# Forgetting-attention value product moved to plain fp32 with two heads per PSUM bank, plus simpler token sums and memory scaling

A Trainium2 kernel in Tile, reviewed for correctness before it was run.

## The reference

~~~python
import math
import jax, jax.numpy as jnp
from jax import lax
import numpy as np
D_MODEL = 1024
BATCH = 1
SEQ = 1024
DEPTH = 1
CHUNK = 64
MEM_TOKENS = 256
SSM_WIDTH = D_MODEL // 2
SSM_GROUP_CH = 16
SSM_GROUPS = SSM_WIDTH // SSM_GROUP_CH
SSM_STATE = 64
FOX_WIDTH = D_MODEL - SSM_WIDTH
FOX_HEAD_DIM = 64
FOX_HEADS = FOX_WIDTH // FOX_HEAD_DIM
Q_BLOCK = 128
IN_PROJ_COLS = SSM_WIDTH + 3 * FOX_WIDTH + FOX_HEADS
XA_HEADS = 4
XA_HEAD_DIM = D_MODEL // XA_HEADS
FFN_HIDDEN = int(math.ceil(8 * D_MODEL / 3 / 256) * 256)
RMS_EPS = 1e-6
NEG_INF = -1e30
DT_MIN = 1e-3
DT_MAX = 1e-1
kernel_name = "hybrid_s5_fox_memxattn_block"
def rms_norm(x, g):
    xf = x.astype(jnp.float32)
    y = xf * lax.rsqrt(jnp.mean(xf * xf, axis=-1, keepdims=True) + RMS_EPS)
    return (y * g.astype(jnp.float32)).astype(x.dtype)
def s5_mixer(u, a_re, a_im, log_dt, b_re, b_im, c_re, c_im, d_skip, glu_w, glu_b):
    bsz, seq, _ = u.shape
    uf = u.astype(jnp.float32).reshape(bsz, seq, SSM_GROUPS, SSM_GROUP_CH)
    a = lax.complex(a_re.astype(jnp.float32), a_im.astype(jnp.float32))
    dt = jnp.exp(log_dt.astype(jnp.float32))[:, None]
    a_bar = jnp.exp(a * dt)
    b = lax.complex(b_re.astype(jnp.float32), b_im.astype(jnp.float32))
    b_bar = ((a_bar - 1.0) / a)[..., None] * b
    bu = jnp.einsum('bsgi,gni->bsgn', uf.astype(jnp.complex64), b_bar)
    a_seq = jnp.broadcast_to(a_bar, bu.shape)
    def combine(left, right):
        a_l, x_l = left
        a_r, x_r = right
        return a_l * a_r, a_r * x_l + x_r
    _, states = lax.associative_scan(combine, (a_seq, bu), axis=1)
    c = lax.complex(c_re.astype(jnp.float32), c_im.astype(jnp.float32))
    y = jnp.real(jnp.einsum('bsgn,gin->bsgi', states, c))
    y = y + d_skip.astype(jnp.float32).reshape(SSM_GROUPS, SSM_GROUP_CH) * uf
    y = y.reshape(bsz, seq, SSM_WIDTH)
    g = jax.nn.gelu(y)
    out = g * jax.nn.sigmoid(g @ glu_w.astype(jnp.float32) + glu_b.astype(jnp.float32))
    return out.astype(u.dtype)
def forgetting_attention(q, k, v, f_logit):
    bsz, seq, heads, hd = q.shape
    scale = 1.0 / math.sqrt(hd)
    cum_log_f = jnp.cumsum(jax.nn.log_sigmoid(f_logit.astype(jnp.float32)), axis=1)
    cum_log_f = jnp.transpose(cum_log_f, (0, 2, 1))
    outs = []
    for blk in range(seq // Q_BLOCK):
        q0 = blk * Q_BLOCK
        k_end = q0 + Q_BLOCK
        qb = q[:, q0:k_end]
        kb = k[:, :k_end]
        vb = v[:, :k_end]
        s = jnp.einsum('bqhd,bkhd->bhqk', qb, kb).astype(jnp.float32) * scale
        bias = cum_log_f[:, :, q0:k_end, None] - cum_log_f[:, :, None, :k_end]
        q_pos = q0 + jnp.arange(Q_BLOCK)
        k_pos = jnp.arange(k_end)
        mask = q_pos[:, None] >= k_pos[None, :]
        s = jnp.where(mask, s + bias, NEG_INF)
        p = jax.nn.softmax(s, axis=-1)
        outs.append(jnp.einsum('bhqk,bkhd->bqhd', p.astype(v.dtype), vb))
    return jnp.concatenate(outs, axis=1)
def memory_cross_attention(h, mem_n, wq, wkv, wo):
    bsz, seq, _ = h.shape
    m = mem_n.shape[1]
    q = (h @ wq).reshape(bsz, seq, XA_HEADS, XA_HEAD_DIM)
    kv = mem_n @ wkv
    k = kv[..., :D_MODEL].reshape(bsz, m, XA_HEADS, XA_HEAD_DIM)
    v = kv[..., D_MODEL:].reshape(bsz, m, XA_HEADS, XA_HEAD_DIM)
    s = jnp.einsum('bqhd,bmhd->bhqm', q, k).astype(jnp.float32) / math.sqrt(XA_HEAD_DIM)
    p = jax.nn.softmax(s, axis=-1)
    o = jnp.einsum('bhqm,bmhd->bqhd', p.astype(v.dtype), v).reshape(bsz, seq, D_MODEL)
    return o @ wo
def swiglu(h, w_gate, w_up, w_down):
    return (jax.nn.silu(h @ w_gate) * (h @ w_up)) @ w_down
def setup_inputs(seed: int = 0) -> dict:
    key = jax.random.key(seed)
    ks = jax.random.split(key, 40)
    f32 = jnp.float32
    def dense(k, fan_in, shape):
        return jax.random.normal(k, shape, f32) * fan_in ** -0.5
    def gain(k, n):
        return jnp.ones((n,), f32) + 0.02 * jax.random.normal(k, (n,), f32)
    n_idx = jnp.arange(SSM_STATE, dtype=f32)
    a_re = -0.5 + 0.01 * jax.random.normal(ks[4], (SSM_GROUPS, SSM_STATE), f32)
    a_im = math.pi * n_idx[None, :] + 0.01 * jax.random.normal(ks[5], (SSM_GROUPS, SSM_STATE), f32)
    log_dt = jax.random.uniform(ks[6], (SSM_GROUPS,), f32, math.log(DT_MIN), math.log(DT_MAX))
    b_scale = (2.0 * SSM_GROUP_CH) ** -0.5
    c_scale = (2.0 * SSM_STATE) ** -0.5
    return {
        "x": jax.random.normal(ks[0], (BATCH, SEQ, D_MODEL), f32),
        "mem": jax.random.normal(ks[1], (BATCH, MEM_TOKENS, D_MODEL), f32),
        "mix_pre_g": gain(ks[2], D_MODEL),
        "w_in": dense(ks[3], D_MODEL, (D_MODEL, IN_PROJ_COLS)),
        "ssm_a_re": a_re,
        "ssm_a_im": a_im,
        "ssm_log_dt": log_dt,
        "ssm_b_re": jax.random.normal(ks[7], (SSM_GROUPS, SSM_STATE, SSM_GROUP_CH), f32) * b_scale,
        "ssm_b_im": jax.random.normal(ks[8], (SSM_GROUPS, SSM_STATE, SSM_GROUP_CH), f32) * b_scale,
        "ssm_c_re": jax.random.normal(ks[9], (SSM_GROUPS, SSM_GROUP_CH, SSM_STATE), f32) * c_scale,
        "ssm_c_im": jax.random.normal(ks[10], (SSM_GROUPS, SSM_GROUP_CH, SSM_STATE), f32) * c_scale,
        "ssm_d": jax.random.normal(ks[11], (SSM_WIDTH,), f32),
        "ssm_glu_w": dense(ks[12], SSM_WIDTH, (SSM_WIDTH, SSM_WIDTH)),
        "ssm_glu_b": 0.01 * jax.random.normal(ks[13], (SSM_WIDTH,), f32),
        "fox_f_bias": jax.random.uniform(ks[14], (FOX_HEADS,), f32, 1.0, 4.0),
        "ssm_out_g": gain(ks[15], SSM_WIDTH),
        "fox_out_g": gain(ks[16], FOX_WIDTH),
        "w_out": dense(ks[17], D_MODEL, (D_MODEL, D_MODEL)),
        "mix_post_g": gain(ks[18], D_MODEL),
        "xa_pre_g": gain(ks[19], D_MODEL),
        "mem_g": gain(ks[20], D_MODEL),
        "xa_wq": dense(ks[21], D_MODEL, (D_MODEL, D_MODEL)),
        "xa_wkv": dense(ks[22], D_MODEL, (D_MODEL, 2 * D_MODEL)),
        "xa_wo": dense(ks[23], D_MODEL, (D_MODEL, D_MODEL)),
        "xa_post_g": gain(ks[24], D_MODEL),
        "ffn_pre_g": gain(ks[25], D_MODEL),
        "w_gate": dense(ks[26], D_MODEL, (D_MODEL, FFN_HIDDEN)),
        "w_up": dense(ks[27], D_MODEL, (D_MODEL, FFN_HIDDEN)),
        "w_down": dense(ks[28], FFN_HIDDEN, (FFN_HIDDEN, D_MODEL)),
        "ffn_post_g": gain(ks[29], D_MODEL),
    }
def reference(x, mem, mix_pre_g, w_in, ssm_a_re, ssm_a_im, ssm_log_dt, ssm_b_re, ssm_b_im,
              ssm_c_re, ssm_c_im, ssm_d, ssm_glu_w, ssm_glu_b, fox_f_bias, ssm_out_g, fox_out_g,
              w_out, mix_post_g, xa_pre_g, mem_g, xa_wq, xa_wkv, xa_wo, xa_post_g,
              ffn_pre_g, w_gate, w_up, w_down, ffn_post_g):
    bsz, seq, _ = x.shape
    mem_n = rms_norm(mem, mem_g)
    for _layer in range(DEPTH):
        h = rms_norm(x, mix_pre_g)
        proj = h @ w_in
        o0 = SSM_WIDTH
        u = proj[..., :o0]
        q = proj[..., o0:o0 + FOX_WIDTH].reshape(bsz, seq, FOX_HEADS, FOX_HEAD_DIM)
        k = proj[..., o0 + FOX_WIDTH:o0 + 2 * FOX_WIDTH].reshape(bsz, seq, FOX_HEADS, FOX_HEAD_DIM)
        v = proj[..., o0 + 2 * FOX_WIDTH:o0 + 3 * FOX_WIDTH].reshape(bsz, seq, FOX_HEADS, FOX_HEAD_DIM)
        f_logit = proj[..., o0 + 3 * FOX_WIDTH:] + fox_f_bias
        y_ssm = s5_mixer(u, ssm_a_re, ssm_a_im, ssm_log_dt, ssm_b_re, ssm_b_im,
                         ssm_c_re, ssm_c_im, ssm_d, ssm_glu_w, ssm_glu_b)
        y_fox = forgetting_attention(q, k, v, f_logit).reshape(bsz, seq, FOX_WIDTH)
        y_mix = jnp.concatenate([rms_norm(y_ssm, ssm_out_g), rms_norm(y_fox, fox_out_g)], axis=-1)
        x = x + rms_norm(y_mix @ w_out, mix_post_g)
        h = rms_norm(x, xa_pre_g)
        x = x + rms_norm(memory_cross_attention(h, mem_n, xa_wq, xa_wkv, xa_wo), xa_post_g)
        h = rms_norm(x, ffn_pre_g)
        x = x + rms_norm(swiglu(h, w_gate, w_up, w_down), ffn_post_g)
    return x
_drawn_inputs = setup_inputs
def setup_inputs(seed=0):
    import zlib
    import numpy as np
    out = dict(_drawn_inputs(seed))
    spreads = {}
    factors = {'mix_pre_g': 2.737,
     'ssm_a_re': 64.0,
     'ssm_glu_b': 8.0,
     'ssm_out_g': 5.457,
     'fox_out_g': 5.034,
     'mix_post_g': 3.697,
     'xa_pre_g': 4.335,
     'mem_g': 3.072,
     'xa_post_g': 13.452,
     'ffn_pre_g': 10.933,
     'ffn_post_g': 24.232}
    for name, (base, spread) in spreads.items():
        noise = np.random.default_rng([zlib.crc32(name.encode()), seed]).standard_normal(out[name].shape)
        drawn = base * np.exp(spread * noise) if base else spread * noise
        out[name] = __import__('jax').numpy.asarray(drawn.astype(out[name].dtype))
    for name, factor in factors.items():
        out[name] = (out[name] * factor).astype(out[name].dtype)
    return out
~~~

## The kernel before

This version passed the check below.

Parts that the change does not touch are left out, as marked.

~~~python
from contextlib import ExitStack
import concourse.bass as bass
import concourse.tile as tile
from concourse import mybir
from concourse.masks import make_identity
from concourse._compat import with_exitstack
F32 = mybir.dt.float32
F32R = mybir.dt.float32r
BF16 = mybir.dt.bfloat16
AF = mybir.ActivationFunctionType
ALU = mybir.AluOpType
PSUM = bass.MemoryType.PSUM
DRAM = bass.MemoryType.DRAM
P = 128
S = 1024
D = 1024
KT = D // P
NT = S // P
EPS = 1e-6
NEG = -1e30
NH = 8
NG = 32
NP = NG // 2
L = 8
NC = S // L
XH = 4
NF = 22
TWO_PI = 6.283185307179586
C1 = 6.28125
C2 = TWO_PI - C1
MAGIC = 12582912.0
POOL_T = (1, 3, 5)
RATE = 1.02
HP = 16 * (L - 1)
V1_AT = (2, 1, 1, 1, 1)
HID = ("11", "12", "22", "S1", "S2", "S3", "S4")
EVB = 13
OPB = 10
def bc(ap, axis, n):
    ap = ap.unsqueeze(axis)
    shape = list(ap.shape)
# ... lines 42 to 44 left out
def layer(ctx: ExitStack, tc: tile.TileContext, a, out):
    nc = tc.nc
    dve, act, pool, pe, sp = nc.vector, nc.scalar, nc.gpsimd, nc.tensor, nc.sync
    const = ctx.enter_context(tc.tile_pool(name="const", bufs=1))
    small = ctx.enter_context(tc.tile_pool(name="small", bufs=3))
    slabp = ctx.enter_context(tc.tile_pool(name="slabp", bufs=16))
    front = ctx.enter_context(ExitStack())
    t4 = front.enter_context(tc.tile_pool(name="t4", bufs=1))
    rawp = front.enter_context(tc.tile_pool(name="rawp", bufs=2))
    whlp = front.enter_context(tc.tile_pool(name="whlp", bufs=3))
    psg = ctx.enter_context(tc.tile_pool(name="psg", bufs=4, space=PSUM))
    two = ctx.enter_context(ExitStack())
    pss = two.enter_context(tc.tile_pool(name="pss", bufs=2, space=PSUM))
    dram = ctx.enter_context(tc.tile_pool(name="dram", bufs=1, space=DRAM))
    def slab(shape, dt=F32R):
        return slabp.tile(shape, dt, name="slab", tag="slab")
    def whl(shape, dt=F32R):
        return whlp.tile(shape, dt, name="whl", tag="whl")
    def raw(shape):
        return rawp.tile(shape, F32, name="raw", tag="raw")
    def g_ps(shape):
        return psg.tile(shape, F32, name="g", tag="g")
    def s_ps(shape):
        return pss.tile(shape, F32, name="s", tag="s")
    def sm(n, name):
        return small.tile([P, n], F32, name=name, tag=name)
    ident = const.tile([P, P], F32, name="ident")
    make_identity(nc, ident)
    identb = const.tile([P, P], BF16, name="identb")
    dve.tensor_copy(identb, ident)
    ones = const.tile([P, 1], F32, name="ones")
    dve.memset(ones, 1.0)
    epsc = const.tile([P, 2], F32, name="epsc")
    for i in range(2):
        dve.memset(epsc[:, i:i + 1], (EPS, 4 * EPS)[i])
    maskb = const.tile([P, P], BF16, name="maskb")
# ... lines 81 to 83 left out
    gains = const.tile([P, 5, KT], F32, name="gains")
# ... lines 85 to 87 left out
    glub = const.tile([P, 4], F32, name="glub")
    sp.dma_start(out=glub, in_=a["glu_b"])
    dve.tensor_scalar(out=glub, in0=glub, scalar1=0.5, scalar2=None, op0=ALU.mult)
    r_s = const.tile([P, NT], F32, name="r_s")
    r_f = const.tile([P, NT], F32, name="r_f")
    fb = const.tile([8, 1], F32, name="fb")
    sp.dma_start(out=fb, in_=a["f_bias"])
    def split(hi, lo, src, mul=None, lo_eng=None):
        first = act.activation(out=hi, in_=src, func=AF.Copy, scale=1.0 if mul is None else mul)
        if mul is None:
            (lo_eng or dve).tensor_tensor(out=lo, in0=src, in1=hi.bitcast(F32), op=ALU.subtract)
        else:
            dve.scalar_tensor_tensor(out=lo, in0=src, scalar=mul, in1=hi.bitcast(F32),
                                     op0=ALU.mult, op1=ALU.subtract)
        return first
    def mm3(ps, lh, ll, rh, rl, first, last):
        pe.matmul(ps, lh, rh, start=first, stop=False)
        pe.matmul(ps, lh, rl, start=False, stop=False)
        pe.matmul(ps, ll, rh, start=False, stop=last)
    def rsqrt_mean(r, ss, n, eps=EPS, ahead=None):
        w = r.shape[1]
# ... lines 109 to 111 left out
        else:
# ... lines 113 to 115 left out
            dve.tensor_scalar(out=half, in0=bias, scalar1=-0.5, scalar2=None, op0=ALU.mult)
        act.activation(out=y, in_=ss, func=AF.Ln, scale=1.0 / n, bias=bias)
        last = act.activation(out=y, in_=y, func=AF.Exp, scale=-0.5)
        dve.tensor_scalar(out=v, in0=ss, scalar1=-0.5 / n, scalar2=half, op0=ALU.mult, op1=ALU.add)
        if w == 1:
# ... lines 121 to 126 left out
    boost = 5000
    stA, stB, stC = pool, sp, pool
    def tables(name):
        tc.keep_in_program_order(act.preload_act_table_set(name))
    def load_w(src, shape, first=0, stage=None):
        w = tt(stage, [P, D]) if stage else raw([P, D])
        hl = whl([P, 2, D])
        if not first:
            sp.dma_start(out=w, in_=src)
        for cs in (slice(0, first), slice(first, D)):
            if cs.start < cs.stop:
                if first:
                    sp.dma_start(out=w[:, cs], in_=src[:, cs])
                with tc.high_priority(offset=boost):
                    split(hl[:, 0, cs], hl[:, 1, cs], w[:, cs])
        v = hl.rearrange("p t (a b) -> p t a b", b=shape)
        return v[:, 0], v[:, 1]
    def row_bcast(r, n):
        rb = t2t([P, n * P]) if n == 2 else tt("d", [P, n * P])
        ps = (s_ps if n > 4 else g_ps)([P, n * P])
        for j in range(n):
            pe.transpose(ps[:, j * P:(j + 1) * P], r[:, j:j + 1].broadcast_to([P, P]), ident)
        for j in range(0, n, 4):
            cs = slice(j * P, min(j + 4, n) * P)
            act.activation(out=rb[:, cs], in_=ps[:, cs], func=AF.Copy)
        return rb
    qk_d = dram.tile([8, P, S], F32, name="qk_d")
    v_d = dram.tile([NT, P, 2 * 512], F32, name="v_d")
    h_d = dram.tile([16, NG, HP + P], F32, name="h_d")
    T_d = dram.tile([2, P, 16 * P], F32, name="T_d")
    nc_d = dram.tile([NH, S], F32, name="nc_d")
    t1_d = dram.tile([L, NC, D], F32, name="t1_d")
    kv_d = dram.tile([16, P, 256], F32, name="kv_d")
    x1_d = dram.tile([NT, P, D], F32, name="x1_d")
    x2_d = dram.tile([NT, P, D], F32, name="x2_d")
    t_d = dram.tile([8, P, 4, 512], F32, name="t_d")
    hs_d = dram.tile([len(HID), NF // 2, P, 512], F32, name="hs_d")
    wt_d = dram.tile([NF // 2, P, 2, 2, 512], F32, name="wt_d")
    wd_d = dram.tile([2, 2, NF // 2, P, 512], F32, name="wd_d")
    BUFS = {"a": 2, "b": 2, "c": 3, "d": 1, "e": 1, "t2": 3, "yt": 2}
    def tt(tag, shape=None, dt=F32):
        return t4.tile(shape or [P, S], dt, name=tag, tag=tag, bufs=BUFS[tag])
    def t2t(shape, dt=F32):
        return tt("t2", shape, dt)
    def x_fetch(xts, k, n=1):
        x2t = slab([P, 2, S], F32) if k % 2 == 0 else xts[-1][0]
        xts.append((x2t, x2t[:, k % 2]))
        for cs in (slice(i * S // n, (i + 1) * S // n) for i in range(n)):
            sp.dma_start(out=xts[k][1][:, cs], in_=a["xT"][k * P:(k + 1) * P, cs])
    def x_split(xts, xs, k, n=1):
        for cs in (slice(i * S // n, (i + 1) * S // n) for i in range(n)):
            hi = split(xs[0][k][:, cs], xs[1][k][:, cs], xts[k][1][:, cs], g_mix[:, k:k + 1])
        return hi
    def x_square(xts, acc, k):
        if k == 0:
            act.activation(out=acc, in_=xts[k][1], func=AF.Square)
        else:
            sq = tt("b")
            act.activation(out=sq, in_=xts[k][1], func=AF.Square)
            dve.tensor_tensor(out=acc, in0=acc, in1=sq, op=ALU.add)
    def by_chunk(x):
        return x.rearrange("p (c j) -> p j c", j=L)
    def x_stats(acc):
        r = const.tile([P, L], F32, name="r_x")
        ps = s_ps([P, L])
        for j in range(L):
            pe.matmul(ps[:, j:j + 1], acc[:, j * P:(j + 1) * P], ones[:, 0:1], start=True, stop=True)
        rsqrt_mean(r, ps, D)
        return r, row_bcast(r, L)
    def token_sums(sv, sq, first, p0=0, p1=P):
        n = sv.shape[1]
        ps = g_ps([P, n])
        for j in range(n):
            pe.matmul(ps[:, j:j + 1], sq[:, j * P:(j + 1) * P], ones[p0:p1, 0:1], start=True, stop=True)
        if first:
            dve.tensor_copy(sv, ps)
        else:
            dve.tensor_tensor(out=sv, in0=ps, in1=sv, op=ALU.add)
    def proj_tile(w, xH, xL, evac, ahead=False):
        halves = []
        for h in range(2):
            hs = slice(h * 512, (h + 1) * 512)
            ps = g_ps([P, 512])
            for k in range(KT):
                mm3(ps, w[0][:, k], w[1][:, k], xH[k][:, hs], xL[k][:, hs], k == 0, k == KT - 1)
            halves.append((h, hs, ps))
            if ahead:
                if h == 0:
                    continue
                yield
            with tc.high_priority(offset=boost):
                while halves:
                    evac(*halves.pop(0))
            yield
    def u_load(k):
        w = raw([P, 512])
        sp.dma_start(out=w, in_=a["w_u"][k])
        hl = whl([P, 2, 512])
        split(hl[:, 0], hl[:, 1], w)
        return hl
    def u_part(banks, k, w, xh, xl):
        for j, ps in enumerate(banks):
            mm3(ps, xh[:, j * P:(j + 1) * P], xl[:, j * P:(j + 1) * P], w[:, 0], w[:, 1], k == 0, k == KT - 1)
    def u_keep(us, banks):
        for j, ps in enumerate(banks):
            p = ps.rearrange("c (g i) -> c g i", i=16)
            act.activation(out=us[0][:, :, L - 1 - j], in_=p[:, 0:16], func=AF.Copy)
            done = dve.tensor_copy(us[1][:, :, L - 1 - j], p[:, 16:32])
            if j == 3:
                last = done
        return us, last
    def u_scale(us, r):
        for j in range(L):
            a_, b_ = (u[:, :, L - 1 - j] for u in us)
            act.activation(out=a_, in_=a_, func=AF.Copy, scale=r[:, j:j + 1])
            dve.tensor_scalar(out=b_, in0=b_, scalar1=r[:, j:j + 1], scalar2=None, op0=ALU.mult)
    def qk_tile(i, xH, xL, rb, ahead=False):
        o = tt("a")
        def evac(h, hs, ps):
            dve.scalar_tensor_tensor(out=by_chunk(o)[:, 4 * h:4 * h + 4], in0=ps.rearrange("p (j c) -> p j c", j=4),
                                     scalar=-0.125 if i < 4 else 1.0,
                                     in1=rb[0][:, hs].rearrange("p (j c) -> p j c", j=4), op0=ALU.mult, op1=ALU.mult)
        yield from proj_tile(load_w(a["w_f"][i], P), xH, xL, evac, ahead)
        stA.dma_start(out=qk_d[i], in_=o)
    def v_tiles(c, xH, xL, r):
        def evac(ps, r, j, vf, vo):
            act.activation(out=vf, in_=ps, func=AF.Copy, scale=r[:, j:j + 1])
            split(vo[:, :, 0], vo[:, :, 1], vf.rearrange("p (h d) -> p h d", d=64))
        if c == 0:
            ws = load_vf()
            ftok = tt("yt", [P, NT, NH])
            gate.append(ftok)
        else:
            ws = [load_w(a["w_v"][2 * c + kk], 256) for kk in range(2)]
        n = 256 + (NH if c == 0 else 0)
        for j in range(NT):
            ts = slice(j * P, (j + 1) * P)
            ps = g_ps([P, n])
            for k in range(KT):
                wh, wl = ws[k // 4]
                mm3(ps, xH[k][:, ts], xL[k][:, ts], wh[:, k % 4], wl[:, k % 4], k == 0, k == KT - 1)
            vf = t2t([P, 256])
            if c == 0:
                vo = t2t([P, 4, 2, 64], F32R)
            else:
                if j % 2 == 0:
                    pair = tt("a", [P, 2, 4, 2, 64], F32R)
                vo = pair[:, j % 2]
            with tc.high_priority(offset=boost):
                evac(ps[:, 0:256], r, j, vf, vo)
                if c == 0:
                    act.activation(out=ftok[:, j], in_=ps[:, 256:n], func=AF.Copy, scale=r[:, j:j + 1])
            stA.dma_start(out=v_d.rearrange("t (c j) d -> j (t c) d", j=L)[j, :, c * 512:c * 512 + 512], in_=vo.rearrange("p h t d -> p (h t d)").bitcast(F32))
            yield
    def load_vf():
        ws = []
        wg = raw([P, KT, NH])
        sp.dma_start(out=wg, in_=a["w_g"])
        for kk in range(2):
            w = raw([P, 4, 256])
            sp.dma_start(out=w.rearrange("p a b -> p (a b)"), in_=a["w_v"][kk])
            hl = whl([P, 2, 4, 256 + NH])
            with tc.high_priority(offset=boost):
                split(hl[:, 0, :, 0:256], hl[:, 1, :, 0:256], w)
                split(hl[:, 0, :, 256:], hl[:, 1, :, 256:], wg[:, 4 * kk:4 * kk + 4])
            ws.append((hl[:, 0], hl[:, 1]))
        return ws
    def f_gate(ftok):
        ps = s_ps([P, S])[0:NH]
        for j in range(NT):
            pe.transpose(ps[:, j * P:(j + 1) * P], ftok[:, j], ident)
        f, fl = ps, tt("a", [NH, S])
        dve.tensor_scalar(out=f, in0=ps, scalar1=fb, scalar2=None, op0=ALU.add)
        f = f.rearrange("p (j c) -> p c j", j=L)
        fc = fl.rearrange("p (c j) -> p c j", j=L)
        act.activation(out=fc, in_=f, func=AF.Abs)
        act.activation(out=fl, in_=fl, func=AF.Exp, scale=-1.0)
        act.activation(out=fl, in_=fl, func=AF.Ln, bias=1.0)
        dve.scalar_tensor_tensor(out=fc, in0=f, scalar=0.0, in1=fc, op0=ALU.min, op1=ALU.subtract)
        dve.tensor_tensor_scan(out=fl, data0=fl, data1=fl, initial=0.0, op0=ALU.add, op1=ALU.min)
        stA.dma_start(out=nc_d, in_=fl)
    def cmul(o_re, o_im, x_re, x_im, y_re, y_im, t):
        dve.tensor_tensor(out=t[0], in0=x_re, in1=y_re, op=ALU.mult)
# ... lines 310 to 314 left out
    def ssm():
# ... lines 316 to 326 left out
        AW = sp3[:, 0:288].rearrange("p (k t q) -> p k t q", t=2, q=16)
        AP = sp3[:, 288:672].rearrange("p (k t q) -> p k t q", t=2, q=16)
        AR = sp3[:, 672:928].rearrange("p (k t q) -> p k t q", t=2, q=16)
# ... lines 330 to 393 left out
        BR, BI = bc(Bre, 2, L), bc(Bim, 2, L)
# ... lines 395 to 414 left out
        U = [slab([P, 16, NC], F32) for _ in range(2)]
# ... lines 416 to 424 left out
        V = [slab([P, NP, NC], F32) for _ in range(2)]
# ... lines 426 to 442 left out
        def outputs():
# ... lines 444 to 449 left out
            for hf in range(2):
                c_re, c_im = (slab([P, 8, 9, 16], F32) for _ in range(2))
                for qh in range(2):
# ... lines 453 to 455 left out
                    CR, CI = bc(cre[:, qs], 2, 9), bc(cim[:, qs], 2, 9)
# ... lines 457 to 549 left out
        SS = [slab([P, 16, NC], F32) for _ in range(2)]
        for hf in range(2):
            Sv = SS[hf].rearrange("p (q g) (k s) -> p q g k s", g=2, s=16)
            qs = slice(hf * 8, hf * 8 + 8)
            for g2 in range(2):
                r_ = slice(g2 * 64, g2 * 64 + 64)
                act.activation(out=Sv[0:64, :, g2, 0], in_=cr[r_, qs], func=AF.Copy)
                act.activation(out=Sv[64:128, :, g2, 0], in_=ci[r_, qs], func=AF.Copy)
            C_ = [bc(c[:, qs], 2, 7) for c in (cr, ci)]
            A_ = [bc(AP[:, 1:8, t, qs].rearrange("p k q -> p q k"), 3, 16) for t in range(2)]
            for ri in range(2):
# ... lines 561 to 566 left out
                for g2 in range(2):
                    act.activation(out=Sv[ri * 64:ri * 64 + 64, :, g2, 1:8], in_=t_[g2 * 64:g2 * 64 + 64], func=AF.Copy)
                yield
        T = [slab([P, 16, P], F32) for _ in range(2)]
# ... lines 571 to 575 left out
    def ssm_out():
        U, T, SS, mo = ssm_made
        for s_ in range(2):
            go = slab([P, 2, L, P], F32)
            with tc.high_priority(offset=boost):
                for b in range(4):
                    ps = g_ps([P, 4, NC])
                    for g in range(4):
                        pe.matmul(ps[:, g], U[s_][:, 4 * b + g], T[s_][:, 4 * b + g], start=True, stop=False)
                        pe.matmul(ps[:, g], SS[s_][:, 4 * b + g], mo[s_][:, 4 * b + g], start=False, stop=True)
                    act.activation(out=go[:, b // 2].rearrange("c j (g i) -> c g j i", i=16)[:, 4 * (b % 2):4 * (b % 2) + 4],
                                   in_=ps.rearrange("c g (j i) -> c g j i", i=16), func=AF.Gelu_apprx_tanh)
            yield
            for ft in range(2):
                hl = slab([P, 2, S])
                for b in range(2):
                    tp = g_ps([P, 4, NC])
                    for j in range(4):
                        pe.transpose(tp[:, j], go[:, ft, 4 * b + j], ident)
                    cs = slice(512 * b, 512 * b + 512)
                    split(hl[:, 0, cs], hl[:, 1, cs], tp.rearrange("p j c -> p (j c)"))
                gl.append(hl)
                yield
    def glu(ys):
        gw = []
        for i in range(2):
            w = raw([P, 2, 512])
            sp.dma_start(out=w, in_=a["glu_w"][i])
            hl = whl([P, 2, 2, 512])
            split(hl[:, 0], hl[:, 1], w)
            gw.append(hl)
        sv = const.tile([P, NT], F32, name="sv_s")
        sq, sums = tt("d"), []
        for ct in range(4):
            cs = slice(ct * P, (ct + 1) * P)
            hl = slab([P, 2, S])
            for h in range(2):
                hs = slice(h * 512, h * 512 + 512)
                ps = g_ps([P, 512])
                for k in range(4):
                    w = gw[k // 2]
                    mm3(ps, w[:, 0, k % 2, cs], w[:, 1, k % 2, cs], gl[k][:, 0, hs], gl[k][:, 1, hs], k == 0, k == 3)
                th, y = t2t([P, 512]), t2t([P, 512])
                act.activation(out=th, in_=ps, func=AF.Tanh, scale=0.5, bias=glub[:, ct:ct + 1])
                dve.tensor_tensor(out=y, in0=gl[ct][:, 0, hs].bitcast(F32), in1=gl[ct][:, 1, hs].bitcast(F32), op=ALU.add)
                dve.scalar_tensor_tensor(out=y, in0=th, scalar=1.0, in1=y, op0=ALU.add, op1=ALU.mult)
                split(hl[:, 0, hs], hl[:, 1, hs], y, g_out[:, ct:ct + 1])
                while sums:
                    token_sums(*sums.pop())
                act.activation(out=sq[:, hs], in_=y, func=AF.Square)
                sums.append((sv[:, 4 * h:4 * h + 4], sq[:, hs], ct == 0))
                if h == 1:
                    ys.append(hl)
                yield
        token_sums(*sums.pop())
        ys_stat.append(sv)
    def glu_stats():
        sv, = ys_stat
        tables("natural_log_exp_and_others")
        rsqrt_mean(r_s, sv, 512, 4 * EPS)
    def fox(yf):
        heads, units, pts = {}, {}, {}
        sv = const.tile([P, NT], F32, name="sv_f")
        def prepare(h):
            r0 = (h % 2) * 64
            qs = tt("a", [P, S], F32R)
            ka = slab([P, 2, S])
            ncb = tt("b")
            sp.dma_start(out=ncb, in_=nc_d[h:h + 1, :].broadcast_to([P, S]))
            heads[h] = (qs, ka, ncb)
            eng = dve if h < 2 else pool
            for hf in range(2):
                hs = slice(hf * 512, hf * 512 + 512)
                qk = tt("d" if h == 0 and hf else "e", [P, 2, 512])
                qd, kd = qk[:, 0], qk[:, 1]
                for rr in (0, 64):
                    sp.dma_start(out=qd[rr:rr + 64], in_=qk_d[h // 2, r0:r0 + 64, hs])
                    sp.dma_start(out=kd[rr:rr + 64], in_=qk_d[4 + h // 2, r0:r0 + 64, hs])
                yield
                with behind():
                    act.activation(out=qs[:, hs], in_=qd, func=AF.Copy)
                    eng.tensor_tensor(out=qs[64:128, hs], in0=qd[64:128], in1=qs[64:128, hs].bitcast(F32),
                                      op=ALU.subtract)
                    split(ka[:, 0, hs], ka[:, 1, hs], kd, lo_eng=eng)
        last = []
        def behind():
            return tc.issue_after(last[-1].ins) if last else ExitStack()
        def scores(h, t):
# ... lines 664 to 666 left out
            qt = qs[:, t * P:(t + 1) * P]
            for c0 in range(0, ke, 512):
                c1 = min(ke, c0 + 512)
                dg = c1 == ke
                pe.matmul(ps[:, c0:c1], qt, ka[:, 0, c0:c1], start=True, stop=False)
                pe.matmul(ps[:, c0:c1], qt, ka[:, 1, c0:c1], start=False, stop=not dg)
                if dg:
                    pe.matmul(ps[:, ke - P:ke], identb, maskb, start=False, stop=True)
            sc = tt("c")
            nlr = sm(3, "nlr")
            nm, l, rl = (nlr[:, i:i + 1] for i in range(3))
            dve.tensor_tensor_reduce(out=sc[:, :ke], in0=ps[:, :ke], in1=ncb[:, :ke], scale=1.0,
                                     scalar=3e38, op0=ALU.add, op1=ALU.min, accum_out=nm)
            last.append(act.activation(out=sc[:, :ke], in_=sc[:, :ke], func=AF.Exp, scale=-1.0, bias=nm, accum_out=l))
            dve.reciprocal(out=rl, in_=l)
            if t in POOL_T and h > 1:
                pool.tensor_tensor(out=sc[:, :ke], in0=sc[:, :ke], in1=rl.broadcast_to([P, ke]), op=ALU.mult)
            else:
                dve.tensor_scalar(out=sc[:, :ke], in0=sc[:, :ke], scalar1=rl, scalar2=None, op0=ALU.mult)
            units[h, t] = sc
        def turn(h, t):
            tt = t % 2
            if tt == 0:
                pts[h, t // 2] = slab([P, 8, 256]), slab([P, 8, 256])
            pth, ptl = pts[h, t // 2]
            sc = units.pop((h, t))
            for k0 in range(0, t + 1, 4):
                n = min(4, t + 1 - k0)
                tp = g_ps([P, 4, P])
                for k in range(n):
                    pe.transpose(tp[:, k], sc[:, (k0 + k) * P:(k0 + k + 1) * P], ident)
                split(pth[:, k0:k0 + n, tt * P:(tt + 1) * P], ptl[:, k0:k0 + n, tt * P:(tt + 1) * P], tp[:, :n])
        def values(h, qc):
            r0 = (h % 2) * 64
            pth, ptl = pts[h, qc]
            yp = g_ps([P, 256])
            nk = 2 * qc + 2
            for k in range(nk):
                w = vs[h // 2][:, k, h % 2]
                c0 = P if k == nk - 1 else 0
                pe.matmul(yp[:, c0:], w, pth[:, k, c0:], start=k == 0, stop=False)
                pe.matmul(yp[:, c0:], w, ptl[:, k, c0:], start=False, stop=k == nk - 1)
            ft, qs_ = h // 2, slice(qc * 256, qc * 256 + 256)
            if h % 2 == 0 and qc == 0:
                yf.append(slab([P, 2, S]))
            w = tt("yt", [P, 256])
            y, sq = w[r0:r0 + 64], w[64 - r0:P - r0]
            act.activation(out=w[0:64], in_=yp[64:P], func=AF.Copy)
            dve.tensor_tensor(out=y, in0=yp[0:64], in1=w[0:64], op=ALU.add)
            split(yf[ft][r0:r0 + 64, 0, qs_], yf[ft][r0:r0 + 64, 1, qs_], y, g_out[r0:r0 + 64, 4 + ft:5 + ft])
            if h < HA:
                act.activation(out=sq, in_=y, func=AF.Square)
                later.append((sv[:, 2 * qc:2 * qc + 2], sq, h == 0, 64 - r0, P - r0))
                return
            if h == HA and qc == 0:
                sums.append(tt("d"))
            total = sums[0][64 - r0:P - r0, qs_]
            if h < HA + 2:
                act.activation(out=total, in_=y, func=AF.Square)
            else:
                act.activation(out=sq, in_=y, func=AF.Square)
                pool.tensor_tensor(out=total, in0=total, in1=sq, op=ALU.add)
        def load_v(hp):
            v = slab([P, NT, 2, P])
            sp.dma_start(out=v.rearrange("p j h d -> p j (h d)").bitcast(F32),
                         in_=v_d[:, :, hp * 256:hp * 256 + 256].rearrange("j p c -> p j c"))
            vs[hp] = v
        seq = [(h, t) for h in range(NH) for t in range(NT)]
        HA, sums = 2, []
        lag = 2
        vs = {}
        drain(prepare(0))
        load_v(0)
        later = []
        for n in range(-lag, len(seq) + 1):
            if n + lag < len(seq):
                h, t = seq[n + lag]
                scores(h, t)
                if t == 1 and h + 1 < NH:
                    nxt = prepare(h + 1)
                if t % 2 and h + 1 < NH:
                    step(nxt)
                if t == 5 and h % 2 and h + 1 < NH:
                    load_v(h // 2 + 1)
            if 0 <= n < len(seq):
                h, t = seq[n]
                turn(h, t)
            yield
            if 0 < n:
                h, t = seq[n - 1]
                if t % 2:
                    values(h, t // 2)
                    if len(later) > 1 or h >= HA and later:
                        token_sums(*later.pop(0))
        while later:
            token_sums(*later.pop(0))
        token_sums(sv, sums[0], False)
        rsqrt_mean(r_f, sv, 512)
    def out_ssm(ys):
        for cc in range(4):
            wh, wl = load_w(a["w_out_s"][cc], 256)
            for j0 in range(0, NT, 2):
                o = t2t([P, 2, 256])
                for j in range(j0, j0 + 2):
                    ts = slice(j * P, (j + 1) * P)
                    ps = g_ps([P, 256])
                    for k in range(4):
                        mm3(ps, ys[k][:, 0, ts], ys[k][:, 1, ts], wh[:, k], wl[:, k], k == 0, k == 3)
                    act.activation(out=o[:, j - j0], in_=ps, func=AF.Copy, scale=r_s[:, j:j + 1])
                    if j == j0:
                        yield
                stB.dma_start(out=t1_d.rearrange("j c d -> c j d")[:, j0:j0 + 2, cc * 256:cc * 256 + 256], in_=o)
                yield
    def drain(*gens):
        gens = [g for g in gens if g is not None]
        while gens:
            for g in list(gens):
                try:
# ... lines 785 to 787 left out
    def step(g, n=1):
        for _ in range(n):
            if next(g, "end") == "end":
                return
    ys, yf, gl, ys_stat, r_mem, gate, ssm_made = [], [], [], [], [], [], []
    def mem_stats():
        ss = const.tile([P, 2], F32, name="ss_mem")
        for j in range(2):
            m = raw([P, D])
            sp.dma_start(out=m, in_=a["mem"][j * P:(j + 1) * P, :])
            act.activation(out=m, in_=m, func=AF.Square, accum_out=ss[:, j:j + 1])
        r = const.tile([P, 2], F32, name="r_mem")
        rsqrt_mean(r, ss, D)
        return r
    def in_proj():
        r_mem.append(mem_stats())
        yield from k4
        for i in range(1, 4):
            yield from qk_tile(i + 4, xH, xL, rb)
        for n, _ in enumerate(v_tiles(0, xH, xL, r_x)):
            if n % 2:
                yield
        f_gate(gate[0])
        for i in range(4):
            yield from qk_tile(i, xH, xL, rb)
        drain(gs)
        go = ssm_out()
# ... lines 815 to 818 left out
    def paced(main, *side):
        for n, _ in enumerate(main):
            for gen, first, rate in side:
                if n >= first:
                    step(gen, int((n + 1 - first) * rate) - int((n - first) * rate))
    with tc.high_priority(offset=4 * boost):
        tables("exp_and_others")
    gs = ssm()
    step(gs)
    with tc.high_priority(offset=boost):
        xts = []
        x_fetch(xts, 0, 2)
        xs = [[slab([P, 2, S]) for _ in range(KT // 2)] for _ in range(2)]
        xH, xL = ([x[k // 2][:, k % 2] for k in range(KT)] for x in xs)
        acc_x = tt("d")
# ... lines 834 to 838 left out
        for k in range(1, KT):
            x_fetch(xts, k)
            ws.append(u_load(k))
            x_split(xts, (xH, xL), k)
            u_part(banks, k, ws[k], xH[k], xL[k])
            x_square(xts, acc_x, k - 1)
        x_square(xts, acc_x, KT - 1)
        us = [slab([P, 16, L, 16], F32) for _ in range(2)]
        for t in us:
            dve.memset(t[:, 0, 0, 0:1], 0.0)
        u_c, kept = u_keep(us, banks)
        step(gs)
        with tc.issue_after(kept.ins):
            step(gs, 2)
        rb = []
        k4 = qk_tile(4, xH, xL, rb, ahead=True)
        step(k4)
        r_x, row = x_stats(acc_x)
        rb.append(row)
        u_scale(u_c, r_x)
    v1 = v_tiles(1, xH, xL, r_x)
    pace = [3] * 4 + [2] * 8 + [0] * 8 + [1]
    for n, _ in enumerate(in_proj()):
        step(gs, pace[n] if n < len(pace) else 0)
    tables("exp_and_others")
    def gain_row(i, tag):
        g = tt(tag)
        sp.dma_start(out=g, in_=a["post_g"][i:i + 1, :].broadcast_to([P, D]))
        return g
    def mem_load(r, out):
        rb = row_bcast(r, 2)
        yield
        mh, ml = slab([P, KT, 256]), slab([P, KT, 256])
        for k in range(0, KT, 4):
            m = raw([P, 4, 256])
            sp.dma_start(out=m, in_=a["memT"].rearrange("(k p) m -> p k m", p=P)[:, k:k + 4])
            dve.tensor_tensor(out=m, in0=m, in1=bc(rb, 1, 4), op=ALU.mult)
            for kk in range(4):
                split(mh[:, k + kk], ml[:, k + kk], m[:, kk], g_mem[:, k + kk:k + kk + 1])
                if kk % 2:
                    yield
        out.extend((mh, ml))
    def mem_tile(i, mh, ml):
        wh, wl = load_w(a["wkv"][i], P)
        ps = g_ps([P, 256])
        for k in range(KT):
            mm3(ps, wh[:, k], wl[:, k], mh[:, k], ml[:, k], k == 0, k == KT - 1)
        o = t2t([P, 256])
        act.activation(out=o, in_=ps, func=AF.Copy)
        stB.dma_start(out=kv_d[i], in_=o)
    def fillers():
# ... lines 890 to 903 left out
    def build_a(c):
        for t in range(2):
            Ah[c, t], Al[c, t] = slab([P, 4, 512]), slab([P, 4, 512])
        for h in range(2):
            hd = 2 * c + h
            kr = t2t([P, 2, 256])
            sp.dma_start(out=kr, in_=kv_d[2 * hd:2 * hd + 2].rearrange("d p m -> p d m"))
            kh = tt("ea"[h * (1 - c)], [P, 2, 2, 256], F32R)
            split(kh[:, 0], kh[:, 1], kr)
            wq = [load_w(a["wqT"][2 * hd + d], P) for d in range(2)]
            ms = slice(h * 256, h * 256 + 256)
            for ft in range(0, KT, 2):
                ps = g_ps([P, 2, 256])
                for f in range(2):
                    for d in range(2):
                        mm3(ps[:, f], wq[d][0][:, ft + f], wq[d][1][:, ft + f], kh[:, 0, d], kh[:, 1, d], d == 0, d == 1)
                for f in range(2):
                    split(Ah[c, ft // 4][:, ft % 4 + f, ms], Al[c, ft // 4][:, ft % 4 + f, ms], ps[:, f],
                          g_xa[:, ft + f:ft + f + 1])
                yield
    gp = fillers()
    paced(fox(yf), (gp, 0, RATE))
    drain(gp)
    two.close()
    psx = ctx.enter_context(tc.tile_pool(name="psx", bufs=4, space=PSUM))
    def x_ps(shape):
        return psx.tile(shape, F32, name="x", tag="x")
# ... lines 931 to 970 left out
    r3 = const.tile([P, NT], F32, name="r3")
# ... lines 972 to 1037 left out
    NAMES = ("11", "21", "22", "12", "T3", "T2", "T4", "T1")
    hB, tail, R = {}, [None, None], {}
    def hslab(name):
        hB[name] = slab([P, 4, 512]), slab([P, 4, 512])
    def hload(name, after=True):
        head = slice(0, (4 if name == "T1" else 3) * P)
        hi, lo = (x[:, :, head] for x in hB[name])
# ... lines 1045 to 1087 left out
    VW = [slab([P, 2, D]) for _ in range(KT)]
# ... lines 1089 to 1109 left out
    GU = ("w_gate", "w_up")
# ... lines 1111 to 1149 left out
    NPAIR = NF // 2
    def product(ps, w, name, first):
        (wh, wl), (bh, bl) = w, hB[name]
        for k in range(4):
# ... lines 1154 to 1156 left out
    class Products:
# ... lines 1158 to 1163 left out
        def keep(self, n):
            t = ev()
            act.activation(out=t, in_=self.b[n], func=AF.Copy)
            return t
        def add(self, n, t, new=True):
            o = ev() if new else t
            dve.tensor_tensor(out=o, in0=self.b[n], in1=t, op=ALU.add)
            return o
        def p1(self, w):
            product(self.bank(1), w, "11", True)
        def p2(self, w):
            product(self.bank(1), w, "21", False)
    def ev():
        return evp.tile([P, 512], F32, name="ev", tag="ev")
# ... lines 1178 to 1203 left out
    def wd_sums(k):
# ... lines 1205 to 1208 left out
        w = wtp.tile([P, 2, 2, 256], F32, name="wt", tag="wt")
# ... lines 1210 to 1222 left out
    tile_pool = lambda name, bufs: fst.enter_context(tc.tile_pool(name=name, bufs=bufs, reuse_waits="tile"))
    evp, ssp, opp, wtp = (tile_pool("evp", EVB), tile_pool("ssp", 3), tile_pool("opp", OPB), tile_pool("wtp", 1))
    hid, made = {}, [None]
    def op(src):
        o = opp.tile([P, 2, 4, P], F32R, name="op", tag="op")
        split(o[:, 0], o[:, 1], src)
        return o[:, 0], o[:, 1]
    def operands(i, m):
# ... lines 1231 to 1234 left out
        s2, s3, s4 = (ssp.tile([P, 4, P], F32, name="ss", tag="ss") for _ in range(3))
# ... lines 1236 to 1298 left out
    lp = lambda name, bufs: lst.enter_context(tc.tile_pool(name=name, bufs=bufs, reuse_waits="tile"))
    cp, bp, accp, gp_ = lp("cp", 5), lp("bp", 2), lp("accp", 1), lp("gp", 1)
    g_fq = gp_.tile([P, D], F32, name="g_fq")
    sp.dma_start(out=g_fq, in_=a["post_g"][3:4, :].broadcast_to([P, D]))
    ssq = gp_.tile([P, 2, 4, 2], F32, name="ssq")
    acc = [[accp.tile([P, D], F32, name=f"acc{t}{j}") for j in range(4)] for t in range(2)]
    T_AT = {"T1": (0, 0), "T3": (0, 1), "T4": (1, 0), "T2": (1, 1)}
# ... lines 1306 to 1316 left out
    LO, HI = slice(0, 512), slice(512, 1024)
    def square(t, j, h, src):
        sq = bp.tile([P, 512], F32, name="sq", tag="sq")
# ... lines 1320 to 1348 left out
    def finish(t, j):
        tile_ = slice((2 * j + t) * P, (2 * j + t + 1) * P)
        r = sm(1, "r")
        x2 = cp.tile([P, D], F32, name="x2", tag="x2")
# ... lines 1353 to 1363 left out
    DOWN = ((1, "11", "B11", None), (6, "S2", "T2", None), (2, "12", "B21", 1), (5, "S1", "T1", 6),
# ... lines 1365 to 1425 left out
def kernel(**inputs):
# ... lines 1427 to 1431 left out
    aps = {k: nc.dram_tensor(f"in_{k}", v.shape, mybir.dt.from_np(v.dtype), kind="ExternalInput").ap()
           for k, v in arrays.items()}
    out = nc.dram_tensor("out_0_dram", (S, D), F32, kind="ExternalOutput").ap()
# ... lines 1435 to 1439 left out
~~~

## The change

The attention probabilities and V are kept as single fp32 tiles instead of hi/lo pairs, which halves the DRAM copy of V and replaces each split of a transposed block with one copy shared between ScalarE and VectorE. The two heads of a pair are multiplied into the lower and upper 64 partitions of one PSUM tile through column tiling, so evacuation, gain and squares run once per pair on all 128 partitions. Sums of squares for the SSM and attention outputs are accumulated elementwise in one tile and reduced over partitions once at the end. The memory scaling is done per 128-row block, so that splitting can begin earlier.

~~~diff
--- before.py
+++ after.py
@@ -150,9 +150,9 @@
             cs = slice(j * P, min(j + 4, n) * P)
             act.activation(out=rb[:, cs], in_=ps[:, cs], func=AF.Copy)
         return rb
     qk_d = dram.tile([8, P, S], F32, name="qk_d")
-    v_d = dram.tile([NT, P, 2 * 512], F32, name="v_d")
+    v_d = dram.tile([NT, P, 512], F32, name="v_d")
     h_d = dram.tile([16, NG, HP + P], F32, name="h_d")
     T_d = dram.tile([2, P, 16 * P], F32, name="T_d")
     nc_d = dram.tile([NH, S], F32, name="nc_d")
     t1_d = dram.tile([L, NC, D], F32, name="t1_d")
@@ -192,17 +192,14 @@
         for j in range(L):
             pe.matmul(ps[:, j:j + 1], acc[:, j * P:(j + 1) * P], ones[:, 0:1], start=True, stop=True)
         rsqrt_mean(r, ps, D)
         return r, row_bcast(r, L)
-    def token_sums(sv, sq, first, p0=0, p1=P):
+    def token_sums(sv, sq):
         n = sv.shape[1]
         ps = g_ps([P, n])
         for j in range(n):
-            pe.matmul(ps[:, j:j + 1], sq[:, j * P:(j + 1) * P], ones[p0:p1, 0:1], start=True, stop=True)
-        if first:
-            dve.tensor_copy(sv, ps)
-        else:
-            dve.tensor_tensor(out=sv, in0=ps, in1=sv, op=ALU.add)
+            pe.matmul(ps[:, j:j + 1], sq[:, j * P:(j + 1) * P], ones[:, 0:1], start=True, stop=True)
+        dve.tensor_copy(sv, ps)
     def proj_tile(w, xH, xL, evac, ahead=False):
         halves = []
         for h in range(2):
             hs = slice(h * 512, (h + 1) * 512)
@@ -248,11 +245,8 @@
                                      in1=rb[0][:, hs].rearrange("p (j c) -> p j c", j=4), op0=ALU.mult, op1=ALU.mult)
         yield from proj_tile(load_w(a["w_f"][i], P), xH, xL, evac, ahead)
         stA.dma_start(out=qk_d[i], in_=o)
     def v_tiles(c, xH, xL, r):
-        def evac(ps, r, j, vf, vo):
-            act.activation(out=vf, in_=ps, func=AF.Copy, scale=r[:, j:j + 1])
-            split(vo[:, :, 0], vo[:, :, 1], vf.rearrange("p (h d) -> p h d", d=64))
         if c == 0:
             ws = load_vf()
             ftok = tt("yt", [P, NT, NH])
             gate.append(ftok)
@@ -265,19 +259,13 @@
             for k in range(KT):
                 wh, wl = ws[k // 4]
                 mm3(ps, xH[k][:, ts], xL[k][:, ts], wh[:, k % 4], wl[:, k % 4], k == 0, k == KT - 1)
             vf = t2t([P, 256])
-            if c == 0:
-                vo = t2t([P, 4, 2, 64], F32R)
-            else:
-                if j % 2 == 0:
-                    pair = tt("a", [P, 2, 4, 2, 64], F32R)
-                vo = pair[:, j % 2]
             with tc.high_priority(offset=boost):
-                evac(ps[:, 0:256], r, j, vf, vo)
+                act.activation(out=vf, in_=ps[:, 0:256], func=AF.Copy, scale=r[:, j:j + 1])
                 if c == 0:
                     act.activation(out=ftok[:, j], in_=ps[:, 256:n], func=AF.Copy, scale=r[:, j:j + 1])
-            stA.dma_start(out=v_d.rearrange("t (c j) d -> j (t c) d", j=L)[j, :, c * 512:c * 512 + 512], in_=vo.rearrange("p h t d -> p (h t d)").bitcast(F32))
+            stA.dma_start(out=v_d.rearrange("t (c j) d -> j (t c) d", j=L)[j, :, c * 256:c * 256 + 256], in_=vf)
             yield
     def load_vf():
         ws = []
         wg = raw([P, KT, NH])
@@ -604,9 +592,9 @@
             hl = whl([P, 2, 2, 512])
             split(hl[:, 0], hl[:, 1], w)
             gw.append(hl)
         sv = const.tile([P, NT], F32, name="sv_s")
-        sq, sums = tt("d"), []
+        acc = tt("d")
         for ct in range(4):
             cs = slice(ct * P, (ct + 1) * P)
             hl = slab([P, 2, S])
             for h in range(2):
@@ -619,16 +607,17 @@
                 act.activation(out=th, in_=ps, func=AF.Tanh, scale=0.5, bias=glub[:, ct:ct + 1])
                 dve.tensor_tensor(out=y, in0=gl[ct][:, 0, hs].bitcast(F32), in1=gl[ct][:, 1, hs].bitcast(F32), op=ALU.add)
                 dve.scalar_tensor_tensor(out=y, in0=th, scalar=1.0, in1=y, op0=ALU.add, op1=ALU.mult)
                 split(hl[:, 0, hs], hl[:, 1, hs], y, g_out[:, ct:ct + 1])
-                while sums:
-                    token_sums(*sums.pop())
-                act.activation(out=sq[:, hs], in_=y, func=AF.Square)
-                sums.append((sv[:, 4 * h:4 * h + 4], sq[:, hs], ct == 0))
+                if ct == 0:
+                    act.activation(out=acc[:, hs], in_=y, func=AF.Square)
+                else:
+                    act.activation(out=th, in_=y, func=AF.Square)
+                    dve.tensor_tensor(out=acc[:, hs], in0=acc[:, hs], in1=th, op=ALU.add)
                 if h == 1:
                     ys.append(hl)
                 yield
-        token_sums(*sums.pop())
+        token_sums(sv, acc)
         ys_stat.append(sv)
     def glu_stats():
         sv, = ys_stat
         tables("natural_log_exp_and_others")
@@ -684,84 +673,78 @@
             else:
                 dve.tensor_scalar(out=sc[:, :ke], in0=sc[:, :ke], scalar1=rl, scalar2=None, op0=ALU.mult)
             units[h, t] = sc
         def turn(h, t):
-            tt = t % 2
-            if tt == 0:
-                pts[h, t // 2] = slab([P, 8, 256]), slab([P, 8, 256])
-            pth, ptl = pts[h, t // 2]
+            odd = t % 2
+            if t in (0, 2, 6):
+                p = slab([P, 8, 256], F32)
+                if t == 0:
+                    pts[h, 0], pts[h, 2] = p[:, 0:2], p[:, 2:8]
+                else:
+                    pts[h, t // 2] = p
+            pt = pts[h, t // 2]
             sc = units.pop((h, t))
             for k0 in range(0, t + 1, 4):
                 n = min(4, t + 1 - k0)
                 tp = g_ps([P, 4, P])
                 for k in range(n):
                     pe.transpose(tp[:, k], sc[:, (k0 + k) * P:(k0 + k + 1) * P], ident)
-                split(pth[:, k0:k0 + n, tt * P:(tt + 1) * P], ptl[:, k0:k0 + n, tt * P:(tt + 1) * P], tp[:, :n])
-        def values(h, qc):
-            r0 = (h % 2) * 64
-            pth, ptl = pts[h, qc]
+                o = pt[:, k0:k0 + n, odd * P:(odd + 1) * P]
+                if (t + k0 // 4) % 2:
+                    dve.tensor_copy(o, tp[:, :n])
+                else:
+                    act.activation(out=o, in_=tp[:, :n], func=AF.Copy)
+        def values(hp, qc):
             yp = g_ps([P, 256])
             nk = 2 * qc + 2
             for k in range(nk):
-                w = vs[h // 2][:, k, h % 2]
                 c0 = P if k == nk - 1 else 0
-                pe.matmul(yp[:, c0:], w, pth[:, k, c0:], start=k == 0, stop=False)
-                pe.matmul(yp[:, c0:], w, ptl[:, k, c0:], start=False, stop=k == nk - 1)
-            ft, qs_ = h // 2, slice(qc * 256, qc * 256 + 256)
-            if h % 2 == 0 and qc == 0:
+                for hh in range(2):
+                    w = vs[hp // 2][:, k, (hp % 2) * P + hh * 64:(hp % 2) * P + hh * 64 + 64]
+                    pe.matmul(yp[hh * 64:hh * 64 + 64, c0:], w, pts[2 * hp + hh, qc][:, k, c0:],
+                              start=k == 0, stop=k == nk - 1, tile_position=(0, 64 * hh))
+            qs_ = slice(qc * 256, qc * 256 + 256)
+            if qc == 0:
                 yf.append(slab([P, 2, S]))
-            w = tt("yt", [P, 256])
-            y, sq = w[r0:r0 + 64], w[64 - r0:P - r0]
-            act.activation(out=w[0:64], in_=yp[64:P], func=AF.Copy)
-            dve.tensor_tensor(out=y, in0=yp[0:64], in1=w[0:64], op=ALU.add)
-            split(yf[ft][r0:r0 + 64, 0, qs_], yf[ft][r0:r0 + 64, 1, qs_], y, g_out[r0:r0 + 64, 4 + ft:5 + ft])
-            if h < HA:
-                act.activation(out=sq, in_=y, func=AF.Square)
-                later.append((sv[:, 2 * qc:2 * qc + 2], sq, h == 0, 64 - r0, P - r0))
-                return
-            if h == HA and qc == 0:
-                sums.append(tt("d"))
-            total = sums[0][64 - r0:P - r0, qs_]
-            if h < HA + 2:
-                act.activation(out=total, in_=y, func=AF.Square)
+                if hp == 0:
+                    totals.append(tt("d"))
+            total, = totals
+            split(yf[hp][:, 0, qs_], yf[hp][:, 1, qs_], yp, g_out[:, 4 + hp:5 + hp])
+            if hp == 0:
+                act.activation(out=total[:, qs_], in_=yp, func=AF.Square)
             else:
-                act.activation(out=sq, in_=y, func=AF.Square)
-                pool.tensor_tensor(out=total, in0=total, in1=sq, op=ALU.add)
-        def load_v(hp):
-            v = slab([P, NT, 2, P])
-            sp.dma_start(out=v.rearrange("p j h d -> p j (h d)").bitcast(F32),
-                         in_=v_d[:, :, hp * 256:hp * 256 + 256].rearrange("j p c -> p j c"))
-            vs[hp] = v
+                sq = tt("yt", [P, 256])
+                act.activation(out=sq, in_=yp, func=AF.Square)
+                pool.tensor_tensor(out=total[:, qs_], in0=total[:, qs_], in1=sq, op=ALU.add)
+        def load_v(c):
+            v = slab([P, NT, 256], F32)
+            sp.dma_start(out=v, in_=v_d[:, :, c * 256:c * 256 + 256].rearrange("j p c -> p j c"))
+            vs[c] = v
         seq = [(h, t) for h in range(NH) for t in range(NT)]
-        HA, sums = 2, []
+        totals = []
         lag = 2
         vs = {}
         drain(prepare(0))
         load_v(0)
-        later = []
         for n in range(-lag, len(seq) + 1):
             if n + lag < len(seq):
                 h, t = seq[n + lag]
                 scores(h, t)
                 if t == 1 and h + 1 < NH:
                     nxt = prepare(h + 1)
                 if t % 2 and h + 1 < NH:
                     step(nxt)
-                if t == 5 and h % 2 and h + 1 < NH:
-                    load_v(h // 2 + 1)
+                if (h, t) == (3, 5):
+                    load_v(1)
             if 0 <= n < len(seq):
                 h, t = seq[n]
                 turn(h, t)
             yield
             if 0 < n:
                 h, t = seq[n - 1]
-                if t % 2:
-                    values(h, t // 2)
-                    if len(later) > 1 or h >= HA and later:
-                        token_sums(*later.pop(0))
-        while later:
-            token_sums(*later.pop(0))
-        token_sums(sv, sums[0], False)
+                if t % 2 and h % 2:
+                    values(h // 2, t // 2)
+        token_sums(sv, totals[0])
         rsqrt_mean(r_f, sv, 512)
     def out_ssm(ys):
         for cc in range(4):
             wh, wl = load_w(a["w_out_s"][cc], 256)
@@ -871,10 +854,10 @@
         mh, ml = slab([P, KT, 256]), slab([P, KT, 256])
         for k in range(0, KT, 4):
             m = raw([P, 4, 256])
             sp.dma_start(out=m, in_=a["memT"].rearrange("(k p) m -> p k m", p=P)[:, k:k + 4])
-            dve.tensor_tensor(out=m, in0=m, in1=bc(rb, 1, 4), op=ALU.mult)
             for kk in range(4):
+                dve.tensor_tensor(out=m[:, kk], in0=m[:, kk], in1=rb, op=ALU.mult)
                 split(mh[:, k + kk], ml[:, k + kk], m[:, kk], g_mem[:, k + kk:k + kk + 1])
                 if kk % 2:
                     yield
         out.extend((mh, ml))
~~~

## The check

The check is the build for the chip, then a run in the instruction-level simulator with its race detector on. The run must end, and the outputs must be finite and agree with the reference within bounds. The ways it can end:

A. it passes
B. a data race: two accesses to the same memory (SBUF, PSUM or DRAM) that nothing orders, a PSUM bank conflict among them
C. a semaphore race: a wait that different increments can meet, or an increment or clear that is not ordered with a wait and can change what the wait sees
D. deadlock or hang: instructions wait on each other for ever, whether the build finds the cycle, the simulator stops, or the run times out
E. NaN or inf turns up in an output or on the way
F. wrong values: finite, but they differ from the reference by more than the check allows
G. a read of memory that was never written or still holds another tile's data, or an access out of bounds
H. the build refuses the kernel: no space, an operand or instruction that the hardware rules do not allow, or a check of the builder such as low-precision accumulation
I. the chip stops the program with an error

## The review, before the run

**PSUM accumulation in `values`.** This is the newest mechanism. `yp` is one bank with two open groups, interleaved over `k`: `yp[hh * 64:hh * 64 + 64, c0:]`, each with `start=k == 0`.
- The Trainium skill's PSUM page says a first matmul clears written-bits over the bank only in the 32-partition quadrants it writes. Head 0 owns quadrants 0–1 and head 1 owns 2–3, so neither start clears the other's bits.
- `tile_position=(0, 64 * hh)` agrees with lhsT starting at partition 0 and output starting at 0 or 64.
- The skill notes that float32r forces the full column group. Here both operands are F32, as in the matmuls of `ssm_out`.
- The last block starts at `c0 = P`. Columns 0–127 then stop at block 2qc, as before.

**Probability tiles.** `turn` allocates at t = 0, 2 and 6. The first slab serves qc 0 (`p[:, 0:2]`, nk = 2) and qc 2 (`p[:, 2:8]`, nk = 6). qc 1 and qc 3 read 4 and 8 blocks of their own slabs. Even t fills columns 0–127 of blocks 0..2qc, and odd t fills columns 128–255 of blocks 0..2qc+1. Every byte read has been written.

**Slab slots (16).** An even head's slabs now wait for the odd head.
- In an odd head the count is four after t = 0 and five at t = 2. It falls to three after `values(hp, 1)`, and returns to four at t = 6.
- Around (3,3), assuming the left-out `fillers` has finished `glu` and is in `out_ssm`, and leaving out `mh`/`ml`: 5 probability + 2 `ka` + 2 V + 2 `yf` + 4 `ys` = 15.
- Around (7,2): 5 + 1 + 1 + 4 = 11. Adding `mh`/`ml` and the first `Ah`/`Al` pair also gives 15.
- If one slab too many is wanted after `turn(h, 2)`, the matmuls of `values(hp, 1)` can still run and release two slabs without a new one.
- At the start of `fox` the old peak was 4 `gl` + 4 `ys` + 2 `ka` + 1 V + 4 + 1 `yf` = 16. The new one is 13.

**Tag "d" (one slot).** The order is `prepare(0)`, then `acc` of `glu`, then `totals`. With `glu` as the first filler, its eight yields put `token_sums(sv, acc)` at about n = 6. `totals` is first written in `values(0, 0)` at n = 10. The order holds with a small margin. `fillers` is not visible, so this is inferred.

**V through DRAM.** The write puts `vf` at `c * 256`. The read takes the same 256 columns, and head 2hp+hh sits at `(hp % 2) * P + hh * 64` of chunk `hp // 2`. The chunk/token rearrangement is unchanged. `load_v(1)` at (3,5) stands where the old code first loaded second-half V, so the write still precedes it. `vs[0]` is last used at n = (4,0), and `vs[1]` is first used in pair 2.

**Token sums.** `acc` and `total` are [128, 1024]. Eight matmuls against `ones` reduce all partitions into [128, 8], copied to `sv` once. `hp == 0` initialises all four `qs_` ranges before any add. In `glu`, `th` is reused for the square only after the VectorE instruction that read it; Tile orders the hazard.

**Evacuation.** The `split` from `yp` gives VectorE one PSUM input, the other being SBUF `hi`. Square reads the same bank on ScalarE; Tile serialises same-bank pairs of two engines within a tile, and `build_a` already shares a bank in this way. `total` is added on GpSimd from SBUF only.

**Other points.** `tt` is no longer shadowed in `turn`, and `values` uses the layer's function. `m[:, kk]` and `rb` are both [128, 256]. `t2` demand in `v_tiles` falls. SBUF tag sizes do not grow. Numerics improve or stay equal, because the transposed probabilities and V are no longer rounded into halves.

The least trusted place is slot order: the `slab` tag in odd heads and tag "d" against the unseen `fillers`. Next is the builder's acceptance of fp32 column tiling. The visible counts close the first, and operand alignment supports the second.

A 0.81, B 0.02, C 0.01, D 0.06, E 0.01, F 0.03, G 0.01, H 0.04, I 0.01
Forecast: A.

## The result

The version passed the check. It also gave the right result on a Trainium2 chip.

## An earlier try

An earlier version of this change was refused by the build:

~~~text
ValueError: Not enough space for pool "whlp" with 24.75 kb per partition, max_allocated=0 in MemoryType.SB. There was 21.28125 kb per partition left
  Pool allocated at kernel.py:54
  line 1416, in kernel: layer(tc, aps, out)
~~~

From that version to this one:

~~~diff
--- before.py
+++ after.py
@@ -157,19 +157,19 @@
     nc_d = dram.tile([NH, S], F32, name="nc_d")
     t1_d = dram.tile([L, NC, D], F32, name="t1_d")
     kv_d = dram.tile([16, P, 256], F32, name="kv_d")
     x1_d = dram.tile([NT, P, D], F32, name="x1_d")
     x2_d = dram.tile([NT, P, D], F32, name="x2_d")
     t_d = dram.tile([8, P, 4, 512], F32, name="t_d")
     hs_d = dram.tile([len(HID), NF // 2, P, 512], F32, name="hs_d")
     wt_d = dram.tile([NF // 2, P, 2, 2, 512], F32, name="wt_d")
     wd_d = dram.tile([2, 2, NF // 2, P, 512], F32, name="wd_d")
-    BUFS = {"a": 2, "b": 2, "c": 3, "d": 1, "e": 1, "f": 1, "t2": 3, "yt": 2}
+    BUFS = {"a": 2, "b": 2, "c": 3, "d": 1, "e": 1, "t2": 3, "yt": 2}
     def tt(tag, shape=None, dt=F32):
         return t4.tile(shape or [P, S], dt, name=tag, tag=tag, bufs=BUFS[tag])
     def t2t(shape, dt=F32):
         return tt("t2", shape, dt)
     def x_fetch(xts, k, n=1):
         x2t = slab([P, 2, S], F32) if k % 2 == 0 else xts[-1][0]
         xts.append((x2t, x2t[:, k % 2]))
         for cs in (slice(i * S // n, (i + 1) * S // n) for i in range(n)):
             sp.dma_start(out=xts[k][1][:, cs], in_=a["xT"][k * P:(k + 1) * P, cs])
@@ -699,31 +699,34 @@
             for k in range(nk):
                 c0 = P if k == nk - 1 else 0
                 for hh in range(2):
                     w = vs[hp // 2][:, k, (hp % 2) * P + hh * 64:(hp % 2) * P + hh * 64 + 64]
                     pe.matmul(yp[hh * 64:hh * 64 + 64, c0:], w, pts[2 * hp + hh, qc][:, k, c0:],
                               start=k == 0, stop=k == nk - 1, tile_position=(0, 64 * hh))
             qs_ = slice(qc * 256, qc * 256 + 256)
             if qc == 0:
                 yf.append(slab([P, 2, S]))
+                if hp == 0:
+                    totals.append(tt("d"))
+            total, = totals
             split(yf[hp][:, 0, qs_], yf[hp][:, 1, qs_], yp, g_out[:, 4 + hp:5 + hp])
             if hp == 0:
                 act.activation(out=total[:, qs_], in_=yp, func=AF.Square)
             else:
                 sq = tt("yt", [P, 256])
                 act.activation(out=sq, in_=yp, func=AF.Square)
                 pool.tensor_tensor(out=total[:, qs_], in0=total[:, qs_], in1=sq, op=ALU.add)
         def load_v(c):
             v = slab([P, NT, 256], F32)
             sp.dma_start(out=v, in_=v_d[:, :, c * 256:c * 256 + 256].rearrange("j p c -> p j c"))
             vs[c] = v
         seq = [(h, t) for h in range(NH) for t in range(NT)]
-        total = tt("f")
+        totals = []
         lag = 2
         vs = {}
         drain(prepare(0))
         load_v(0)
         for n in range(-lag, len(seq) + 1):
             if n + lag < len(seq):
                 h, t = seq[n + lag]
                 scores(h, t)
                 if t == 1 and h + 1 < NH:
@@ -734,19 +737,19 @@
                     load_v(1)
             if 0 <= n < len(seq):
                 h, t = seq[n]
                 turn(h, t)
             yield
             if 0 < n:
                 h, t = seq[n - 1]
                 if t % 2 and h % 2:
                     values(h // 2, t // 2)
-        token_sums(sv, total)
+        token_sums(sv, totals[0])
         rsqrt_mean(r_f, sv, 512)
     def out_ssm(ys):
         for cc in range(4):
             wh, wl = load_w(a["w_out_s"][cc], 256)
             for j0 in range(0, NT, 2):
                 o = t2t([P, 2, 256])
                 for j in range(j0, j0 + 2):
                     ts = slice(j * P, (j + 1) * P)
                     ps = g_ps([P, 256])
~~~

## Why

**SBUF space.** The earlier try decides this point. It kept `total` under its own tag "f", a [128, 1024] fp32 tile, which is 4 KiB per partition. The build then lacked room for "whlp": 24.75 KiB wanted, 21.28125 KiB left, so 3.46875 KiB short. Dropping "f" returns 4 KiB, which on the same layout leaves about 0.53 KiB spare. Everything else new fits slots that already existed: `slab([P, 8, 256], F32)` and `slab([P, NT, 256], F32)` are 8 KiB, a size that other slabs already had.

**The price: tag "d".** It has one slot. Three visible tiles follow each other in fox's phase.
- `drain(prepare(0))` uses "d" first and issues all its accesses before the first `yield` of `fox`.
- `glu` then takes `acc`.
- `totals.append(tt("d"))` is first written in `values(0, 0)`, after the yield of n = 10. The old code first wrote its `sums` tile after the yield of n = 18, eight trips later.

`paced` with `RATE` 1.02 has taken 13 filler steps by then. If `glu` is the first filler, its ninth step reaches `token_sums(sv, acc)`, after the yield of n = 6. So `acc` is last read, in code order, before `totals` is first written. Had `glu` started later, that order could turn over, and `acc` would have to wait for a tile read until the end of `fox`; that variant was not run. `fillers` is left out, so the order is inferred; the pass shows that no deadlock over the slot arose, not which order the code took.

**Two accumulation groups in one bank.** Both heads open with `start=k == 0` while `k` is the outer loop. They stay apart because `yp[hh * 64:hh * 64 + 64, c0:]` puts them in different 32-partition quadrants. The Trainium skill's page "PSUM — Partial Sum Buffer" gives the clearing unit as bank × quadrants written. Side by side in columns of the same partitions, head 1's start would have cleared head 0's bits, and head 0's next matmul would have overwritten its sum (not run).

**Probability tiles.** `p[:, 0:2]` and `p[:, 2:8]` hold 2 and 6 blocks, exactly `nk` for qc 0 and 2. In the last block only columns 128 onward are written, and `c0 = P if k == nk - 1 else 0` reads only those. Reading the whole block would meet unwritten columns.

**Slab count.** Even heads now hold their tiles until the odd head. The visible count near (3,3), leaving out `mh`/`ml`, is 5 probability, 2 `ka`, 2 V, 2 `yf` and, if `out_ssm` is still running, 4 `ys`: 15. `values(1, 1)` then releases two.

**V and sums.** Writer and reader both use `c * 256`. `load_v(1)` at `(3, 5)` is where the old code first loaded second-half V. `hp == 0` and `ct == 0` initialise every range before an add.

**Not settled.** One passing run does not show how close the numbers come to the bound, nor how much slot slack remains inside the unseen fillers. The earlier try was refused for space, so it gives no run result for column tiling or numerics.

## On a chip

A simulator pass alone would leave open whether silicon clears and sets the PSUM written-bits per quadrant as the two interleaved groups need; the Trainium skill's PSUM page reports that as measured on trn2. For this version the printed result settles it further, since the kernel also gave the right result on a Trainium2 chip. Nothing shown covers other inputs or repeated runs.

## The review in hindsight

The forecast was right. The steps that decided it were the quadrant argument ("Head 0 owns quadrants 0–1 and head 1 owns 2–3"), the block counts of the shared probability slab, and the order of the three users of tag "d". The review marked the last as inferred from an unseen `fillers`, which is what the code allows.

Two places were brief. "SBUF tag sizes do not grow" is true and, since no tag is added to a version that built, covers space; the risk of a refusal that the review named was column tiling. The earlier try shows that space was the tight resource: one more 4 KiB tag was enough to be refused. A separate tag for `totals` therefore did not fit. Tag "d" is also where the old code kept its `sums` tile, and the review treated it only as a question of order.

On `mem_load` the review checked shapes only. Moving the multiply into the `kk` loop also makes `rb` live one yield longer, in a tag of three slots (`t2`). That lifetime deserved a line, although it did no harm.

"Numerics improve or stay equal" was asserted without numbers. The run shows only that the result stays within the bounds.

## What to carry to other kernels

When a scratch tile moves into an existing one-slot tag to save space, list the tag's users in order of first write, and count the trips between the last read of one and the first write of the next. When two accumulation groups are open in one PSUM bank, check that their outputs lie in different 32-partition quadrants; different columns are not enough if both groups start with a clearing matmul. For partly filled tiles, match the columns each trip writes with the columns the consumer slices. A multiply or read moved inside a loop with yields can lengthen the life of its operands, so recount those slots too.
